# A change to a kernel

A Trainium2 kernel in Tile for eight cores. Each change is traced through the code before it is run; then its result is given, and at the end why.

## The inputs

From the reference program:

~~~python
D_MODEL = 1024
BATCH = 1
SEQ = 256
DEPTH = 2
DEC_BATCH = 1
DEC_SEQ = 512
PAST_LEN = 128
N_HEADS = 8
N_KV_HEADS = 2
HEAD_DIM = 128
GROUP = N_HEADS // N_KV_HEADS
ATTN_W = N_HEADS * HEAD_DIM
KV_W = N_KV_HEADS * HEAD_DIM
Q_BLOCK = 128
ROPE_THETA = 10000.0
ROPE_AXIS_DIM = HEAD_DIM // 2
GRID_W = 64
D_CONV = 1024
CONV_K = 31
N_BRANCH = 2
D_FF = -(-8 * D_MODEL // (3 * 256)) * 256
EPS = 1e-6
D_IN = ATTN_W + 2 * KV_W + 2 * D_CONV + N_BRANCH * D_MODEL
kernel_name = "hybrid_conv_axial_gqa_encoder"
_drawn_inputs = setup_float32
def setup_float32(seed: int = 0) -> dict:
    key = jax.random.key(0)
    ks = jax.random.split(key, 20)
    f32 = jnp.float32
    def nrm(k, shape, scale):
        return jax.random.normal(k, shape, f32) * scale
    def gain(k, shape):
        return 1.0 + 0.02 * jax.random.normal(k, shape, f32)
    return {
        "x_prompt": nrm(ks[0], (BATCH, SEQ, D_MODEL), 1.0),
        "x_sample": nrm(ks[1], (DEC_BATCH, DEC_SEQ, D_MODEL), 1.0),
        "g_mix": gain(ks[2], (DEPTH, D_MODEL)),
        "w_in": nrm(ks[3], (DEPTH, D_MODEL, D_IN), D_MODEL ** -0.5),
        "g_q": gain(ks[4], (DEPTH, HEAD_DIM)),
        "g_k": gain(ks[5], (DEPTH, HEAD_DIM)),
        "w_dw": nrm(ks[6], (DEPTH, CONV_K, D_CONV), CONV_K ** -0.5),
        "b_dw": nrm(ks[7], (DEPTH, D_CONV), 0.02),
        "ln_g": gain(ks[8], (DEPTH, D_CONV)),
        "ln_b": nrm(ks[9], (DEPTH, D_CONV), 0.02),
        "w_pw": nrm(ks[10], (DEPTH, D_CONV, D_MODEL), D_CONV ** -0.5),
        "b_gate": nrm(ks[11], (DEPTH, N_BRANCH * D_MODEL), 0.02),
        "w_out": nrm(ks[12], (DEPTH, D_MODEL, D_MODEL), D_MODEL ** -0.5),
        "g_ffn": gain(ks[13], (DEPTH, D_MODEL)),
        "w_gu": nrm(ks[14], (DEPTH, D_MODEL, 2 * D_FF), D_MODEL ** -0.5),
        "w_down": nrm(ks[15], (DEPTH, D_FF, D_MODEL), D_FF ** -0.5),
        "g_final": gain(ks[16], (D_MODEL,)),
    }
def setup_float32(seed=0):
    import zlib
    import numpy as np
    out = dict(_drawn_inputs(seed))
    spreads = {}
    factors = {'g_mix': 4.723,
     'g_q': 8.0,
     'g_k': 8.0,
     'b_dw': 2.964,
     'ln_g': 4.964,
     'ln_b': 5.701,
     'b_gate': 8.0,
     'g_ffn': 2.757,
     'g_final': 2.861}
    for name, (base, spread) in spreads.items():
        noise = np.random.default_rng([zlib.crc32(name.encode()), seed]).standard_normal(out[name].shape)
        drawn = base * np.exp(spread * noise) if base else spread * noise
        out[name] = __import__('jax').numpy.asarray(drawn.astype(out[name].dtype))
    for name, factor in factors.items():
        out[name] = (out[name] * factor).astype(out[name].dtype)
    return out
def setup_inputs():
    return {k: jnp.asarray(v).astype(jnp.bfloat16) for k, v in setup_float32(0).items()}
~~~

## The kernel

This version passes the check below.

~~~python
import numpy as np
import ml_dtypes
from concourse import mybir
import concourse.bass as bass
BF = mybir.dt.bfloat16
H = mybir.dt.float16
F32 = mybir.dt.float32
I32 = mybir.dt.int32
ALU = mybir.AluOpType
ACTF = mybir.ActivationFunctionType
AX = mybir.AxisListType
GROUPS = [list(range(8))]
ALL = ("core_a", "core_b", "hbm")
EPS = 1e-6
MAGIC = float(0x5F3759DF)
FSL = 352
def input_shard_spec():
    return {
        "x_prompt": (None, ALL, None),
        "x_sample": (None, ALL, None),
        "w_dw": (None, None, ALL),
        "b_dw": (None, ALL),
    }
def _tables():
    inv = 10000.0 ** (-np.arange(32, dtype=np.float64) / 32)
    t = np.arange(512)
    pos = np.stack([t // 64, t % 64], 0).astype(np.float64)
    cos = np.zeros((128, 512))
    sin = np.zeros((128, 512))
    rot = np.zeros((128, 128))
    for p in range(128):
        ax, half, f = p // 64, (p // 32) % 2, p % 32
        cos[p] = np.cos(pos[ax] * inv[f])
        sin[p] = np.sin(pos[ax] * inv[f])
        if half == 0:
            rot[p + 32, p] = -1.0
        else:
            rot[p - 32, p] = 1.0
    ident = np.eye(128)
    i32 = (np.arange(128)[:, None] % 32 == np.arange(32)[None, :]).astype(np.float64)
    bf = np.concatenate([ident, rot, i32], 1)
    return (
        np.stack([cos, sin], 1).astype(np.float32),
        bf.astype(ml_dtypes.bfloat16),
    )
TG = {"f": dict(tag="f", bufs=6), "h": dict(tag="h", bufs=6)}
class Stream:
    pass
def kernel(tc, ins, outs):
    nc = tc.nc
    pid = nc.partition_id()
    with (
        tc.sbuf_pool(name="const", bufs=1) as cp,
        tc.sbuf_pool(name="wts", bufs=1) as wp,
        tc.sbuf_pool(name="act", bufs=1) as ap_,
        tc.sbuf_pool(name="scr", bufs=1) as sp,
        tc.psum_pool(name="ps", bufs=8) as pp,
    ):
        _body(tc, nc, pid, ins, outs, cp, wp, ap_, sp, pp)
def _body(tc, nc, pid, ins, outs, cp, wp, ab, sp, pp):
    V, A, T = nc.vector, nc.scalar, nc.tensor
    def psum(shape, dt=F32):
        return pp.tile(shape, dt, name="psb", tag="psb")
    def bc(ap, shape):
        return ap.to_broadcast(shape)
    x0 = sp.tile([96, 1024], BF, name="x0", **TG["f"])
    nc.sync.dma_start(out=x0[0:64, :], in_=ins["x_sample"][0])
    nc.scalar.dma_start(out=x0[64:96, :], in_=ins["x_prompt"][0])
    rope_np, cb_np = _tables()
    cbt = nc.inline_tensor(cb_np, name="cb_tab")
    rpt = nc.inline_tensor(rope_np, name="rope_tab")
    cb = cp.tile([128, 288], BF, name="cb")
    nc.sync.dma_start(out=cb[:], in_=cbt[:, :])
    ident, rotm, i32r = cb[:, 0:128], cb[:, 128:256], cb[:, 256:288]
    vec = cp.tile([82, 128], BF, name="vec")
    row = 0
    rows = {}
    def vload(name, src, n):
        nonlocal row
        nc.scalar.dma_start(out=vec[row : row + n, :], in_=src)
        rows[name] = row
        row += n
    for nm in ("g_mix", "g_ffn", "ln_g", "ln_b"):
        vload(nm, ins[nm][:, :].rearrange("l (k p) -> (l k) p", p=128), 16)
    vload("g_final", ins["g_final"][:].rearrange("(k p) -> k p", p=128), 8)
    vload("b_dw", ins["b_dw"][:, :], 2)
    for l in range(2):
        vload(("bg", l), ins["b_gate"][l].rearrange("(t c) -> t c", t=2)[:, bass.ds(pid * 128, 128)], 2)
    vload("g_q", ins["g_q"][:, :], 2)
    vload("g_k", ins["g_k"][:, :], 2)
    W = [dict() for _ in range(2)]
    kp = lambda a: a.rearrange("(k p) c -> p k c", p=128)
    def load_in(l):
        wi = kp(ins["w_in"][l])
        w = wp.tile([128, 8, 5, 128], BF, name="w_proj")
        wkv = wp.tile([128, 8, 512], BF, name="w_kv")
        W[l]["proj"], W[l]["kv"] = w, wkv
        nc.sync.dma_start(out=wkv[:], in_=wi[:, :, 1024:1536])
        for j, off in ((1, 1536), (2, 2560), (0, 0), (3, 3584), (4, 4608)):
            nc.sync.dma_start(out=w[:, :, j, :], in_=wi[:, :, bass.ds(pid * 128 + off, 128)])
    def load_pwout(l):
        for nm in ("w_pw", "w_out"):
            w = wp.tile([128, 8, 1024], BF, name=nm)
            W[l][nm] = w
            for h in range(2):
                nc.sync.dma_start(out=w[:, 4 * h : 4 * h + 4, :], in_=kp(ins[nm][l])[:, 4 * h : 4 * h + 4, :])
    def load_gu(l):
        w = wp.tile([128, 8, 2, FSL], BF, name="w_gu")
        W[l]["gu"] = w
        for j in range(2):
            nc.sync.dma_start(out=w[:, :, j, :], in_=kp(ins["w_gu"][l])[:, :, bass.ds(pid * FSL + j * 2816, FSL)])
    def load_down(l):
        w = wp.tile([128, 8, 3, 1024], BF, name="w_down")
        W[l]["down"] = w
        src = ins["w_down"][l].rearrange("(r x) c -> r x c", x=FSL)
        for r in range(8):
            nc.sync.dma_start(out=w[:, r, 0:2, :], in_=src[r, 0:256, :].rearrange("(t p) c -> p t c", p=128))
        nc.sync.dma_start(out=w[0:96, :, 2, :], in_=src[:, 256:352, :].rearrange("r p c -> p r c"))
    load_in(0)
    rope = cp.tile([128, 2, 512], F32, name="rope")
    nc.sync.dma_start(out=rope[:], in_=rpt[:, :, :])
    cos, sin = rope[:, 0, :], rope[:, 1, :]
    ropk = {}
    for nm, n in (("S", 64), ("P", 32)):
        t = cp.tile([128, 2, n], F32, name="ropk" + nm)
        nc.scalar.dma_start(out=t[:], in_=rpt[:, :, bass.ds(pid * n, n)])
        ropk[nm] = t
    dwt = cp.tile([64, 128], BF, name="dwt")
    V.memset(dwt[:], 0.0)
    for l in range(2):
        for i in range(4):
            nq = 8 if i < 3 else 7
            nc.scalar.dma_start(
                out=dwt[l * 32 : l * 32 + 4 * nq, 32 * i : 32 * i + 32],
                in_=ins["w_dw"][l, 8 * i : 8 * i + nq, :].rearrange("q (j c) -> q j c", j=4),
            )
    load_pwout(0)
    load_gu(0)
    load_down(0)
    identh = cp.tile([128, 128], H, name="identh")
    V.tensor_copy(identh[:], ident)
    ones_d = cp.tile([128, 128], BF, name="ones_d")
    V.memset(ones_d[:], 1.0 / 1024)
    ones_h = cp.tile([128, 128], BF, name="ones_h")
    V.memset(ones_h[:], 0.5)
    ptv = psum([128, 82], BF)
    T.transpose(ptv[:], vec[:], ident[0:82, 0:82])
    vecs = cp.tile([128, 82], F32, name="vecs")
    V.tensor_copy(vecs[:], ptv[:])
    half = cp.tile([128, 4], F32, name="half")
    V.tensor_scalar(half[:], vecs[:, rows[("bg", 0)] : rows[("bg", 0)] + 4], 0.5, None, ALU.mult)
    ptw = psum([128, 64], BF)
    T.transpose(ptw[:], dwt[:], ident[0:64, 0:64])
    dwq = cp.tile([128, 64], F32, name="dwq")
    V.tensor_scalar(dwq[:], ptw[:], 0.5, None, ALU.mult)
    wconv, rgq, rgk = [], [], []
    for l in range(2):
        wc = cp.tile([128, 32, 32], BF, name=f"wconv{l}")
        V.tensor_tensor(
            wc[:],
            bc(dwq[:, l * 32 : l * 32 + 32].unsqueeze(2), [128, 32, 32]),
            bc(i32r.unsqueeze(1), [128, 32, 32]),
            ALU.mult,
        )
        wconv.append(wc)
        for lst, nm in ((rgq, "g_q"), (rgk, "g_k")):
            t = cp.tile([128, 128], BF, name=f"r{nm}{l}")
            V.tensor_scalar(t[:], rotm, vecs[:, rows[nm] + l : rows[nm] + l + 1], None, ALU.mult)
            lst.append(t)
    def vcol(nm, l, n=8):
        r = rows[nm] + (l * n if nm != "g_final" else 0)
        return vecs[:, r : r + n]
    streams = []
    ptx = psum([128, 8, 96], BF)
    for k in range(8):
        T.transpose(ptx[:, k, :], x0[:, k * 128 : (k + 1) * 128], ident[0:96, 0:96])
    for nm, n, off, oi in (("S", 64, 0, 1), ("P", 32, 64, 0)):
        s = Stream()
        s.nm, s.n, s.N, s.oi = nm, n, 8 * n, oi
        s.nt = s.N // 128
        s.x = ab.tile([128, 8, n], F32, name="x" + nm)
        V.tensor_copy(s.x[:], ptx[:, :, off : off + n])
        s.hs = ab.tile([128, 8, n], H, name="hs" + nm)
        s.agh = ab.tile([128, 8, 8, n], H, name="agh" + nm)
        s.zb = ab.tile([128, s.N + 2], H, name="zb" + nm)
        s.z4 = ab.tile([128, 4, s.N + 8], H, name="z4" + nm)
        nc.gpsimd.memset(s.zb[:], 0.0)
        nc.gpsimd.memset(s.z4[:], 0.0)
        s.zs = ab.tile([128, 8, n], H, name="zs" + nm)
        s.zr = ab.tile([128, 8, n], H, name="zr" + nm)
        s.fs = ab.tile([128, 8, 3, n], H, name="fs" + nm)
        nc.gpsimd.memset(s.fs[:], 0.0)
        streams.append(s)
    def rsqrt(x, shape, nm):
        y = sp.tile(shape, F32, name="rsy" + nm)
        u = sp.tile(shape, F32, name="rsu" + nm)
        V.tensor_scalar(y[:].bitcast(I32), x.bitcast(I32), -0.5, MAGIC, ALU.mult, ALU.add)
        for _ in range(2):
            V.scalar_tensor_tensor(u[:], y[:], -0.5, y[:], ALU.mult, ALU.mult)
            V.tensor_tensor(u[:], u[:], x, ALU.mult)
            V.scalar_tensor_tensor(y[:], u[:], 1.5, y[:], ALU.add, ALU.mult)
        return y
    def exchange(s, dst, src, pat, kind):
        with tc.collective(replica_groups=GROUPS, shared_outs=[dst[:]], sems=1, stream=s.nm) as cc:
            inc = cc.remote_dma_broadcast_einops(dst[:], src[:], remote_sem=cc.sems[0], **{kind: pat})
            cc.wait_inc(cc.sems[0], inc, acquire=[dst[:]])
    def a2a(s, dst, src):
        pat = "R p S f -> S p R f" if len(src.shape) == 3 else "R p S k f -> S p R k f"
        exchange(s, dst, src, pat, "rearrange")
    def rms(s, gcol, dst, lo=None):
        n = s.n
        sq = sp.tile([128, 8, n], BF, name="sq" + s.nm, **TG["h"])
        A.activation(sq[:], s.x[:], ACTF.Square)
        xg = sp.tile([128, 8, n], F32, name="xg" + s.nm, **TG["f"])
        V.tensor_tensor(xg[:], s.x[:], bc(gcol.unsqueeze(2), [128, 8, n]), ALU.mult)
        st = psum([128, n])
        for k in range(8):
            T.matmul(st[:], ones_d[:], sq[:, k, :], start=(k == 0), stop=(k == 7))
        ms = sp.tile([128, n], F32, name="ms" + s.nm)
        V.tensor_scalar(ms[:], st[:], EPS, None, ALU.add)
        r = rsqrt(ms[:], [128, n], s.nm)
        rb = bc(r[:].unsqueeze(1), [128, 8, n])
        if lo is None:
            V.tensor_tensor(dst[:], xg[:], rb, ALU.mult)
        else:
            V.tensor_tensor(xg[:], xg[:], rb, ALU.mult)
            A.activation(dst[:], xg[:], ACTF.Copy)
            V.tensor_tensor(lo[:], xg[:], dst[:], ALU.subtract)
    def norm_ag(s, gcol, split=False):
        s.hl = sp.tile([128, 8, s.n], H, name="hl" + s.nm, **TG["h"]) if split else None
        rms(s, gcol, s.hs, s.hl)
        exchange(s, s.agh, s.hs, "R p k f -> S p R k f", "repeat")
    def kv(s, l):
        n = s.n
        w = W[l]["kv"]
        s.kvs = ab.tile([128, 8, 3 if l == 0 else 2, n], H, name="kvs" + s.nm, tag="sx" + s.nm)
        s.agkv = ab.tile([128, 3 if l == 0 else 2, 8, n], H, name="agkv" + s.nm, tag="rx" + s.nm)
        ps = psum([128, 4, n])
        ns = 3 if l == 0 else 2
        for m in range(4):
            srcs = [s.hs, s.hl] if l == 0 and m < 2 else [s.hs]
            for i, h in enumerate(srcs):
                for k in range(8):
                    T.matmul(
                        ps[:, m, :], w[:, k, m * 128 : (m + 1) * 128], h[:, k, :],
                        start=(i == 0 and k == 0), stop=(i == len(srcs) - 1 and k == 7),
                    )
        kb = sp.tile([128, 2, n], H, name="kb" + s.nm)
        A.activation(kb[:], ps[:, 0:2, :], ACTF.Copy)
        ksq = sp.tile([128, 2, n], H, name="ksq" + s.nm)
        A.activation(ksq[:], ps[:, 0:2, :], ACTF.Square, scale=0.125)
        for g in range(2):
            A.activation(s.kvs[:, 4 * g : 4 * g + 4, 1, :], bc(ps[:, 2 + g : 3 + g, :], [128, 4, n]), ACTF.Copy)
        aux = psum([128, 2, 2, n])
        T.matmul(aux[:, 0, :, :], rgk[l][:], kb[:], start=True, stop=(l > 0))
        if l == 0:
            kbl = sp.tile([128, 2, n], H, name="kbl" + s.nm)
            V.tensor_tensor(kbl[:], ps[:, 0:2, :], kb[:], ALU.subtract)
            T.matmul(aux[:, 0, :, :], rgk[l][:], kbl[:], start=False, stop=True)
        T.matmul(aux[:, 1, :, :], ones_h[:], ksq[:], start=True, stop=True)
        ck = ropk[s.nm]
        t1 = sp.tile([128, 2, n], F32, name="kt1" + s.nm)
        t2 = sp.tile([128, 2, n], F32, name="kt2" + s.nm)
        gk = vecs[:, rows["g_k"] + l : rows["g_k"] + l + 1]
        V.scalar_tensor_tensor(t1[:], ps[:, 0:2, :], gk, bc(ck[:, 0:1, :], [128, 2, n]), ALU.mult, ALU.mult)
        V.tensor_tensor(t2[:], aux[:, 0, :, :], bc(ck[:, 1:2, :], [128, 2, n]), ALU.mult)
        V.tensor_tensor(t1[:], t1[:], t2[:], ALU.add)
        ms = sp.tile([128, 2, n], F32, name="kms" + s.nm)
        V.tensor_scalar(ms[:], aux[:, 1, :, :], EPS, None, ALU.add)
        r = rsqrt(ms[:], [128, 2, n], "k" + s.nm)
        if l == 0:
            V.tensor_tensor(t1[:], t1[:], r[:], ALU.mult)
            for g in range(2):
                d = s.kvs[:, 4 * g : 4 * g + 4, :, :]
                t1b = bc(t1[:, g : g + 1, :], [128, 4, n])
                A.activation(d[:, :, 0, :], t1b, ACTF.Copy)
                V.tensor_tensor(d[:, :, 2, :], t1b, d[:, :, 0, :], ALU.subtract)
        for g in range(2) if l > 0 else ():
            V.tensor_tensor(
                s.kvs[:, 4 * g : 4 * g + 4, 0, :],
                bc(t1[:, g : g + 1, :], [128, 4, n]),
                bc(r[:, g : g + 1, :], [128, 4, n]),
                ALU.mult,
            )
        exchange(s, s.agkv, s.kvs, "R p S k f -> S p k R f", "rearrange")
    def proj(s, l, j):
        ps = psum([128, s.N])
        w = W[l]["proj"]
        for k in range(8):
            T.matmul(ps[:], w[:, k, j, :], s.agh[:, :, k, :], start=(k == 0), stop=(k == 7))
        return ps
    def conv(s, l):
        N = s.N
        pg = proj(s, l, 2)
        th = sp.tile([128, N], F32, name="th" + s.nm, **TG["f"])
        A.activation(th[:], pg[:], ACTF.Tanh, scale=0.5)
        pa = proj(s, l, 1)
        V.scalar_tensor_tensor(s.zb[:, 1 : N + 1], th[:], 1.0, pa[:], ALU.add, ALU.mult)
        for i in range(4):
            d0 = max(0, 14 - 8 * i)
            s0 = d0 - 14 + 8 * i
            ln = min(N + 2 - s0, N + 8 - d0)
            for j in range(4):
                V.tensor_copy(
                    s.z4[32 * i : 32 * i + 32, j, d0 : d0 + ln], s.zb[32 * j : 32 * j + 32, s0 : s0 + ln]
                )
        pc = psum([128, N])
        for q in range(8):
            for j in range(4):
                T.matmul(
                    pc[32 * j : 32 * j + 32, :], wconv[l][:, q * 4 + j, :], s.z4[:, j, q : q + N],
                    start=(q == 0), stop=(q == 7),
                )
        b = rows["b_dw"] + l
        A.activation(s.zs[:].rearrange("p a b -> p (a b)"), pc[:], ACTF.Identity, bias=vecs[:, b : b + 1])
        a2a(s, s.zr, s.zs)
    def attn(s, l):
        N, nt = s.N, s.nt
        pq = proj(s, l, 0)
        qb = sp.tile([128, N], H, name="qb" + s.nm, **TG["h"])
        A.activation(qb[:], pq[:], ACTF.Copy)
        qs = sp.tile([128, N], H, name="qs" + s.nm, **TG["h"])
        A.activation(qs[:], pq[:], ACTF.Square, scale=0.125)
        t1 = sp.tile([128, N], F32, name="qt1" + s.nm, **TG["f"])
        gq = vecs[:, rows["g_q"] + l : rows["g_q"] + l + 1]
        V.scalar_tensor_tensor(t1[:], pq[:], gq, cos[:, 0:N], ALU.mult, ALU.mult)
        pr = psum([128, N])
        T.matmul(pr[:], rgq[l][:], qb[:], start=True, stop=(l > 0))
        if l == 0:
            qbl = sp.tile([128, N], H, name="qbl" + s.nm, **TG["h"])
            V.tensor_tensor(qbl[:], pq[:], qb[:], ALU.subtract)
            T.matmul(pr[:], rgq[l][:], qbl[:], start=False, stop=True)
        pst = psum([128, nt])
        for t in range(nt):
            T.matmul(pst[:, t : t + 1], qs[:, t * 128 : (t + 1) * 128], ones_h[:, 0:1], start=True, stop=True)
        t2 = sp.tile([128, N], F32, name="qt2" + s.nm, **TG["f"])
        V.tensor_tensor(t2[:], pr[:], sin[:, 0:N], ALU.mult)
        qr = sp.tile([128, N], H, name="qr" + s.nm, **TG["h"])
        if l > 0:
            V.tensor_tensor(qr[:], t1[:], t2[:], ALU.add)
        else:
            V.tensor_tensor(t1[:], t1[:], t2[:], ALU.add)
            A.activation(qr[:], t1[:], ACTF.Copy)
            ql = sp.tile([128, N], H, name="ql" + s.nm, **TG["h"])
            V.tensor_tensor(ql[:], t1[:], qr[:], ALU.subtract)
        ms = sp.tile([128, nt], F32, name="qms" + s.nm)
        V.tensor_scalar(ms[:], pst[:], EPS, None, ALU.add)
        r = rsqrt(ms[:], [128, nt], "q" + s.nm)
        rq = sp.tile([128, nt], F32, name="rq" + s.nm)
        V.tensor_scalar(rq[:], r[:], 128.0**-0.5, None, ALU.mult)
        pv = psum([128, nt, 128], H)
        per = 128 // s.n
        for t in range(nt):
            T.transpose(pv[:, t, :], s.agkv[:, 1, t * per : (t + 1) * per, :].rearrange("p a b -> p (a b)"), identh[:])
        v = sp.tile([128, nt, 128], H, name="v" + s.nm, **TG["h"])
        V.tensor_copy(v[:], pv[:])
        s.ys = ab.tile([128, 8, 2, s.n], H, name="ys" + s.nm, tag="sx" + s.nm)
        gates = []
        for j, b in ((3, 0), (4, 1)):
            pgt = proj(s, l, j)
            gt = sp.tile([128, N], F32, name=f"gt{b}{s.nm}", **TG["f"])
            A.activation(gt[:], pgt[:], ACTF.Tanh, scale=0.5, bias=half[:, 2 * l + b : 2 * l + b + 1])
            gates.append(gt)
        V.tensor_scalar(
            s.ys[:, :, 1, :], gates[1][:].rearrange("p (a b) -> p a b", a=8), 0.5, 0.5, ALU.mult, ALU.add
        )
        P = sp.tile([128, nt, N], H, name="P" + s.nm)
        sm = sp.tile([128, nt], F32, name="sm" + s.nm)
        nm = sp.tile([128, nt], F32, name="nm" + s.nm)
        nb = sp.tile([128, nt], F32, name="nb" + s.nm)
        rc = sp.tile([128, nt], F32, name="rc" + s.nm)
        dg = sp.tile([128, nt, 128], H, name="dg" + s.nm, **TG["h"])
        for t in range(nt):
            sc = psum([128, N])
            ts = slice(t * 128, (t + 1) * 128)
            T.matmul(sc[:], qr[:, ts], s.agkv[:, 0, :, :], start=True, stop=(l > 0))
            if l == 0:
                T.matmul(sc[:], qr[:, ts], s.agkv[:, 2, :, :], start=False, stop=False)
                T.matmul(sc[:], ql[:, ts], s.agkv[:, 0, :, :], start=False, stop=True)
            V.tensor_reduce(nm[:, t : t + 1], sc[:], AX.X, ALU.max, negate=True)
            V.tensor_tensor(nb[:, t : t + 1], nm[:, t : t + 1], rq[:, t : t + 1], ALU.mult)
            A.activation(
                P[:, t, :], sc[:], ACTF.Exp, bias=nb[:, t : t + 1], scale=rq[:, t : t + 1],
                accum_out=sm[:, t : t + 1],
            )
            V.reciprocal(rc[:, t : t + 1], sm[:, t : t + 1])
            V.tensor_scalar(dg[:, t, :], identh[:], rc[:, t : t + 1], 0.5, ALU.mult, ALU.mult)
        PT = sp.tile([128, nt, N], H, name="PT" + s.nm)
        for kt in range(nt):
            pt = psum([128, N])
            for t in range(nt):
                T.matmul(
                    pt[:, t * 128 : (t + 1) * 128], P[:, t, kt * 128 : (kt + 1) * 128], dg[:, t, :],
                    start=True, stop=True,
                )
            if kt % 2 == 0:
                V.tensor_copy(PT[:, kt, :], pt[:])
            else:
                A.activation(PT[:, kt, :], pt[:], ACTF.Copy)
        po = psum([128, N])
        for kt in range(nt):
            T.matmul(po[:], v[:, kt, :], PT[:, kt, :], start=(kt == 0), stop=(kt == nt - 1))
        V.scalar_tensor_tensor(
            s.ys[:, :, 0, :],
            gates[0][:].rearrange("p (a b) -> p a b", a=8),
            1.0,
            po[:].rearrange("p (a b) -> p a b", a=8),
            ALU.add,
            ALU.mult,
        )
        s.yr = ab.tile([128, 8, 2, s.n], H, name="yr" + s.nm, tag="rx" + s.nm)
        a2a(s, s.yr, s.ys)
    def mix(s, l):
        n = s.n
        sh = [128, 8, n]
        zsq = sp.tile(sh, BF, name="zsq" + s.nm, **TG["h"])
        A.activation(zsq[:], s.zr[:], ACTF.Square)
        st = psum([128, 2, n])
        for k in range(8):
            T.matmul(st[:, 0, :], ones_d[:], s.zr[:, k, :], start=(k == 0), stop=(k == 7))
        for k in range(8):
            T.matmul(st[:, 1, :], ones_d[:], zsq[:, k, :], start=(k == 0), stop=(k == 7))
        mu = sp.tile([128, n], F32, name="mu" + s.nm)
        V.tensor_copy(mu[:], st[:, 0, :])
        m2 = sp.tile([128, n], F32, name="m2" + s.nm)
        V.tensor_tensor(m2[:], mu[:], mu[:], ALU.mult)
        var = sp.tile([128, n], F32, name="var" + s.nm)
        V.scalar_tensor_tensor(var[:], st[:, 1, :], EPS, m2[:], ALU.add, ALU.subtract)
        V.tensor_scalar(var[:], var[:], EPS, None, ALU.max)
        xc = sp.tile(sh, F32, name="xc" + s.nm, **TG["f"])
        V.tensor_tensor(xc[:], s.zr[:], bc(mu[:].unsqueeze(1), sh), ALU.subtract)
        V.tensor_tensor(xc[:], xc[:], bc(vcol("ln_g", l).unsqueeze(2), sh), ALU.mult)
        r = rsqrt(var[:], [128, n], "l" + s.nm)
        V.tensor_tensor(xc[:], xc[:], bc(r[:].unsqueeze(1), sh), ALU.mult)
        V.tensor_tensor(xc[:], xc[:], bc(vcol("ln_b", l).unsqueeze(2), sh), ALU.add)
        th = sp.tile(sh, F32, name="lth" + s.nm, **TG["f"])
        A.activation(th[:], xc[:], ACTF.Tanh, scale=0.5)
        V.tensor_scalar(th[:], th[:], 0.5, 0.5, ALU.mult, ALU.add)
        sl = sp.tile(sh, H, name="sl" + s.nm, **TG["h"])
        V.tensor_tensor(sl[:], th[:], xc[:], ALU.mult)
        pc = psum(sh)
        w = W[l]["w_pw"]
        for m in range(8):
            for k in range(8):
                T.matmul(pc[:, m, :], w[:, k, m * 128 : (m + 1) * 128], sl[:, k, :], start=(k == 0), stop=(k == 7))
        y = sp.tile(sh, F32, name="y" + s.nm, **TG["f"])
        V.tensor_tensor(y[:], pc[:], s.yr[:, :, 1, :], ALU.mult)
        yb = sp.tile(sh, H, name="yb" + s.nm, **TG["h"])
        V.tensor_tensor(yb[:], y[:], s.yr[:, :, 0, :], ALU.add)
        po = psum(sh)
        w = W[l]["w_out"]
        for m in range(8):
            for k in range(8):
                T.matmul(po[:, m, :], w[:, k, m * 128 : (m + 1) * 128], yb[:, k, :], start=(k == 0), stop=(k == 7))
        V.tensor_tensor(s.x[:], s.x[:], po[:], ALU.add)
        norm_ag(s, vcol("g_ffn", l))
    def ffn_up(s, l):
        N = s.N
        w = W[l]["gu"]
        for m in range(3):
            c0, cn = m * 128, (128 if m < 2 else 96)
            pss = []
            for j in range(2):
                ps = psum([128, N])
                for k in range(8):
                    T.matmul(ps[0:cn, :], w[:, k, j, c0 : c0 + cn], s.agh[:, :, k, :], start=(k == 0), stop=(k == 7))
                pss.append(ps)
            pg, pu = pss
            th = sp.tile([128, N], F32, name="fth" + s.nm, **TG["f"])
            A.activation(th[0:cn, :], pg[0:cn, :], ACTF.Tanh, scale=0.5)
            V.tensor_scalar(th[0:cn, :], th[0:cn, :], 0.5, 0.5, ALU.mult, ALU.add)
            V.tensor_tensor(th[0:cn, :], th[0:cn, :], pg[0:cn, :], ALU.mult)
            V.tensor_tensor(
                s.fs[0:cn, :, m, :],
                th[0:cn, :].rearrange("p (a b) -> p a b", a=8),
                pu[0:cn, :].rearrange("p (a b) -> p a b", a=8),
                ALU.mult,
            )
        s.fr = ab.tile([128, 8, 3, s.n], H, name="fr" + s.nm, tag="rx" + s.nm)
        a2a(s, s.fr, s.fs)
    def ffn_down(s, l):
        n = s.n
        w = W[l]["down"]
        pd = psum([128, 8, n])
        for m in range(8):
            i = 0
            for r in range(8):
                for t in range(3):
                    kk = 128 if t < 2 else 96
                    T.matmul(
                        pd[:, m, :], w[0:kk, r, t, m * 128 : (m + 1) * 128], s.fr[0:kk, r, t, :],
                        start=(i == 0), stop=(i == 23),
                    )
                    i += 1
        V.tensor_tensor(s.x[:], s.x[:], pd[:], ALU.add)
    def final(s):
        n = s.n
        fo = sp.tile([128, 8, n], BF, name="fo" + s.nm, **TG["h"])
        rms(s, vcol("g_final", 0), fo)
        pt = psum([n, 8, 128], BF)
        for k in range(8):
            T.transpose(pt[:, k, :], fo[:, k, :], ident)
        ob = sp.tile([n, 1024], BF, name="ob" + s.nm, **TG["f"])
        A.activation(ob[:], pt[:].rearrange("p a b -> p (a b)"), ACTF.Copy)
        og = wp.tile([n, 8, 1024], BF, name="og" + s.nm, tag="w_pw" if n == 64 else "w_kv")
        exchange(s, og, ob, "R p c -> S p R c", "repeat")
        dst = outs[s.oi][0].rearrange("(r p) c -> p r c", p=n)
        nc.sync.dma_start(out=dst[:, 0:4, :], in_=og[:, 0:4, :])
        nc.scalar.dma_start(out=dst[:, 4:8, :], in_=og[:, 4:8, :])
    for s in streams:
        norm_ag(s, vcol("g_mix", 0), split=True)
    for l in range(2):
        for s in streams:
            kv(s, l)
        for s in streams:
            conv(s, l)
        for s in streams:
            attn(s, l)
        if l == 0:
            load_in(1)
        for s in streams:
            mix(s, l)
        if l == 0:
            load_pwout(1)
        for s in streams:
            ffn_up(s, l)
        if l == 0:
            load_gu(1)
        for s in streams:
            ffn_down(s, l)
            if l == 0:
                norm_ag(s, vcol("g_mix", 1))
            else:
                final(s)
        if l == 0:
            load_down(1)
~~~

## The check

Each version is built for the chip and then run in the instruction-level simulator with its race detector on. The run must end, and the outputs must be finite and agree with the reference within bounds. A version can fail by a data race, a semaphore race, a deadlock, NaN or inf, wrong values, a read of memory that it has not written, or a refusal by the build. The simulator fills memory that was never written with NaN and refuses most reads of bytes that still belong to an earlier tile. Tile gives a tile its slot at its first write; tiles of one tag take their slots in the order in which the code first writes them, while other ready work may be reordered; a deadlock over slots is found when the kernel is built.

## Change 1, to the kernel above

~~~diff
--- before.py
+++ after.py
@@ -72,7 +72,7 @@
     cb = cp.tile([128, 288], BF, name="cb")
     nc.sync.dma_start(out=cb[:], in_=cbt[:, :])
     ident, rotm, i32r = cb[:, 0:128], cb[:, 128:256], cb[:, 256:288]
-    vec = cp.tile([82, 128], BF, name="vec")
+    vec = sp.tile([82, 128], BF, name="vec", **TG["h"])
     row = 0
     rows = {}
     def vload(name, src, n):
@@ -88,35 +88,55 @@
         vload(("bg", l), ins["b_gate"][l].rearrange("(t c) -> t c", t=2)[:, bass.ds(pid * 128, 128)], 2)
     vload("g_q", ins["g_q"][:, :], 2)
     vload("g_k", ins["g_k"][:, :], 2)
+    chain = []
+    def bulk(out, in_, after=None):
+        d = nc.sync.dma_start(out=out, in_=in_)
+        deps = chain[-2:-1] + ([after] if after is not None else [])
+        for o in deps:
+            tc.add_manual_dep(
+                d.ins, o.ins.name,
+                mybir.DependencyInfo(mybir.DependencyClass.Sync, mybir.DependencyReason.DATA), reason="pace",
+            )
+        chain.append(d)
     W = [dict() for _ in range(2)]
     kp = lambda a: a.rearrange("(k p) c -> p k c", p=128)
-    def load_in(l):
+    def load_in(l, js, after=None):
         wi = kp(ins["w_in"][l])
-        w = wp.tile([128, 8, 5, 128], BF, name="w_proj")
-        wkv = wp.tile([128, 8, 512], BF, name="w_kv")
-        W[l]["proj"], W[l]["kv"] = w, wkv
-        nc.sync.dma_start(out=wkv[:], in_=wi[:, :, 1024:1536])
-        for j, off in ((1, 1536), (2, 2560), (0, 0), (3, 3584), (4, 4608)):
-            nc.sync.dma_start(out=w[:, :, j, :], in_=wi[:, :, bass.ds(pid * 128 + off, 128)])
-    def load_pwout(l):
+        if "proj" not in W[l]:
+            W[l]["proj"] = wp.tile([128, 8, 5, 128], BF, name="w_proj")
+            W[l]["kv"] = wp.tile([128, 8, 512], BF, name="w_kv")
+        w, wkv = W[l]["proj"], W[l]["kv"]
+        for j in js:
+            if j == "kv":
+                for h in range(2):
+                    bulk(wkv[:, 4 * h : 4 * h + 4, :], wi[:, 4 * h : 4 * h + 4, 1024:1536], after)
+            else:
+                off = (0, 1536, 2560, 3584, 4608)[j]
+                bulk(w[:, :, j, :], wi[:, :, bass.ds(pid * 128 + off, 128)], after)
+    def load_pwout(l, after=None):
         for nm in ("w_pw", "w_out"):
             w = wp.tile([128, 8, 1024], BF, name=nm)
             W[l][nm] = w
-            for h in range(2):
-                nc.sync.dma_start(out=w[:, 4 * h : 4 * h + 4, :], in_=kp(ins[nm][l])[:, 4 * h : 4 * h + 4, :])
-    def load_gu(l):
+            for h in range(4):
+                bulk(w[:, 2 * h : 2 * h + 2, :], kp(ins[nm][l])[:, 2 * h : 2 * h + 2, :], after)
+    def load_gu(l, after=None):
         w = wp.tile([128, 8, 2, FSL], BF, name="w_gu")
         W[l]["gu"] = w
-        for j in range(2):
-            nc.sync.dma_start(out=w[:, :, j, :], in_=kp(ins["w_gu"][l])[:, :, bass.ds(pid * FSL + j * 2816, FSL)])
-    def load_down(l):
+        for h in range(2):
+            for j in range(2):
+                bulk(
+                    w[:, 4 * h : 4 * h + 4, j, :],
+                    kp(ins["w_gu"][l])[:, 4 * h : 4 * h + 4, bass.ds(pid * FSL + j * 2816, FSL)], after,
+                )
+    def load_down(l, after=None):
         w = wp.tile([128, 8, 3, 1024], BF, name="w_down")
         W[l]["down"] = w
         src = ins["w_down"][l].rearrange("(r x) c -> r x c", x=FSL)
         for r in range(8):
-            nc.sync.dma_start(out=w[:, r, 0:2, :], in_=src[r, 0:256, :].rearrange("(t p) c -> p t c", p=128))
-        nc.sync.dma_start(out=w[0:96, :, 2, :], in_=src[:, 256:352, :].rearrange("r p c -> p r c"))
-    load_in(0)
+            bulk(w[:, r, 0:2, :], src[r, 0:256, :].rearrange("(t p) c -> p t c", p=128), after)
+            if r % 2:
+                bulk(w[0:96, r - 1 : r + 1, 2, :], src[r - 1 : r + 1, 256:352, :].rearrange("r p c -> p r c"), after)
+    load_in(0, [2, 1, "kv"])
     rope = cp.tile([128, 2, 512], F32, name="rope")
     nc.sync.dma_start(out=rope[:], in_=rpt[:, :, :])
     cos, sin = rope[:, 0, :], rope[:, 1, :]
@@ -125,7 +145,7 @@
         t = cp.tile([128, 2, n], F32, name="ropk" + nm)
         nc.scalar.dma_start(out=t[:], in_=rpt[:, :, bass.ds(pid * n, n)])
         ropk[nm] = t
-    dwt = cp.tile([64, 128], BF, name="dwt")
+    dwt = sp.tile([64, 128], BF, name="dwt", **TG["h"])
     V.memset(dwt[:], 0.0)
     for l in range(2):
         for i in range(4):
@@ -134,9 +154,6 @@
                 out=dwt[l * 32 : l * 32 + 4 * nq, 32 * i : 32 * i + 32],
                 in_=ins["w_dw"][l, 8 * i : 8 * i + nq, :].rearrange("q (j c) -> q j c", j=4),
             )
-    load_pwout(0)
-    load_gu(0)
-    load_down(0)
     identh = cp.tile([128, 128], H, name="identh")
     V.tensor_copy(identh[:], ident)
     ones_d = cp.tile([128, 128], BF, name="ones_d")
@@ -170,6 +187,12 @@
     def vcol(nm, l, n=8):
         r = rows[nm] + (l * n if nm != "g_final" else 0)
         return vecs[:, r : r + n]
+    lng, lnb = {}, {}
+    def expand_ln(l):
+        for lst, nm in ((lng, "ln_g"), (lnb, "ln_b")):
+            t = sp.tile([128, 8, 64], H, name=f"{nm}x")
+            A.activation(t[:], bc(vcol(nm, l).unsqueeze(2), [128, 8, 64]), ACTF.Copy)
+            lst[l] = t
     streams = []
     ptx = psum([128, 8, 96], BF)
     for k in range(8):
@@ -191,15 +214,19 @@
         s.fs = ab.tile([128, 8, 3, n], H, name="fs" + nm)
         nc.gpsimd.memset(s.fs[:], 0.0)
         streams.append(s)
-    def rsqrt(x, shape, nm):
+    def rsqrt(x, shape, nm, dt=None):
         y = sp.tile(shape, F32, name="rsy" + nm)
         u = sp.tile(shape, F32, name="rsu" + nm)
         V.tensor_scalar(y[:].bitcast(I32), x.bitcast(I32), -0.5, MAGIC, ALU.mult, ALU.add)
-        for _ in range(2):
+        for it in range(2):
             V.scalar_tensor_tensor(u[:], y[:], -0.5, y[:], ALU.mult, ALU.mult)
             V.tensor_tensor(u[:], u[:], x, ALU.mult)
-            V.scalar_tensor_tensor(y[:], u[:], 1.5, y[:], ALU.add, ALU.mult)
-        return y
+            if it == 1 and dt is not None:
+                yo = sp.tile(shape, dt, name="rso" + nm)
+            else:
+                yo = y
+            V.scalar_tensor_tensor(yo[:], u[:], 1.5, y[:], ALU.add, ALU.mult)
+        return yo
     def exchange(s, dst, src, pat, kind):
         with tc.collective(replica_groups=GROUPS, shared_outs=[dst[:]], sems=1, stream=s.nm) as cc:
             inc = cc.remote_dma_broadcast_einops(dst[:], src[:], remote_sem=cc.sems[0], **{kind: pat})
@@ -221,10 +248,10 @@
         r = rsqrt(ms[:], [128, n], s.nm)
         rb = bc(r[:].unsqueeze(1), [128, 8, n])
         if lo is None:
-            V.tensor_tensor(dst[:], xg[:], rb, ALU.mult)
+            s.mark_h = V.tensor_tensor(dst[:], xg[:], rb, ALU.mult)
         else:
             V.tensor_tensor(xg[:], xg[:], rb, ALU.mult)
-            A.activation(dst[:], xg[:], ACTF.Copy)
+            s.mark_h = A.activation(dst[:], xg[:], ACTF.Copy)
             V.tensor_tensor(lo[:], xg[:], dst[:], ALU.subtract)
     def norm_ag(s, gcol, split=False):
         s.hl = sp.tile([128, 8, s.n], H, name="hl" + s.nm, **TG["h"]) if split else None
@@ -295,15 +322,18 @@
         th = sp.tile([128, N], F32, name="th" + s.nm, **TG["f"])
         A.activation(th[:], pg[:], ACTF.Tanh, scale=0.5)
         pa = proj(s, l, 1)
-        V.scalar_tensor_tensor(s.zb[:, 1 : N + 1], th[:], 1.0, pa[:], ALU.add, ALU.mult)
+        s.mark_z = V.scalar_tensor_tensor(s.zb[:, 1 : N + 1], th[:], 1.0, pa[:], ALU.add, ALU.mult)
         for i in range(4):
             d0 = max(0, 14 - 8 * i)
             s0 = d0 - 14 + 8 * i
             ln = min(N + 2 - s0, N + 8 - d0)
             for j in range(4):
-                V.tensor_copy(
-                    s.z4[32 * i : 32 * i + 32, j, d0 : d0 + ln], s.zb[32 * j : 32 * j + 32, s0 : s0 + ln]
-                )
+                dst = s.z4[32 * i : 32 * i + 32, j, d0 : d0 + ln]
+                src = s.zb[32 * j : 32 * j + 32, s0 : s0 + ln]
+                if i == 3:
+                    A.activation(dst, src, ACTF.Copy)
+                else:
+                    V.tensor_copy(dst, src)
         pc = psum([128, N])
         for q in range(8):
             for j in range(4):
@@ -356,14 +386,17 @@
         V.tensor_copy(v[:], pv[:])
         s.ys = ab.tile([128, 8, 2, s.n], H, name="ys" + s.nm, tag="sx" + s.nm)
         gates = []
+        s.attn_core = lambda: attn_core(s, l, qr, ql if l == 0 else None, rq, v, gates)
         for j, b in ((3, 0), (4, 1)):
             pgt = proj(s, l, j)
             gt = sp.tile([128, N], F32, name=f"gt{b}{s.nm}", **TG["f"])
             A.activation(gt[:], pgt[:], ACTF.Tanh, scale=0.5, bias=half[:, 2 * l + b : 2 * l + b + 1])
             gates.append(gt)
         V.tensor_scalar(
-            s.ys[:, :, 1, :], gates[1][:].rearrange("p (a b) -> p a b", a=8), 0.5, 0.5, ALU.mult, ALU.add
+            s.ys[:, :, 1, :], gates[1][:].rearrange("p (a b) -> p a b", a=8), 0.25, 0.25, ALU.mult, ALU.add
         )
+    def attn_core(s, l, qr, ql, rq, v, gates):
+        N, nt = s.N, s.nt
         P = sp.tile([128, nt, N], H, name="P" + s.nm)
         sm = sp.tile([128, nt], F32, name="sm" + s.nm)
         nm = sp.tile([128, nt], F32, name="nm" + s.nm)
@@ -393,7 +426,7 @@
                     pt[:, t * 128 : (t + 1) * 128], P[:, t, kt * 128 : (kt + 1) * 128], dg[:, t, :],
                     start=True, stop=True,
                 )
-            if kt % 2 == 0:
+            if kt == 0:
                 V.tensor_copy(PT[:, kt, :], pt[:])
             else:
                 A.activation(PT[:, kt, :], pt[:], ACTF.Copy)
@@ -420,30 +453,33 @@
             T.matmul(st[:, 0, :], ones_d[:], s.zr[:, k, :], start=(k == 0), stop=(k == 7))
         for k in range(8):
             T.matmul(st[:, 1, :], ones_d[:], zsq[:, k, :], start=(k == 0), stop=(k == 7))
-        mu = sp.tile([128, n], F32, name="mu" + s.nm)
+        mu = sp.tile([128, n], H, name="mu" + s.nm)
         V.tensor_copy(mu[:], st[:, 0, :])
         m2 = sp.tile([128, n], F32, name="m2" + s.nm)
-        V.tensor_tensor(m2[:], mu[:], mu[:], ALU.mult)
+        A.activation(m2[:], st[:, 0, :], ACTF.Square)
+        xc = sp.tile(sh, H, name="xc" + s.nm, **TG["h"])
+        V.tensor_tensor(xc[:], s.zr[:], bc(mu[:].unsqueeze(1), sh), ALU.subtract)
         var = sp.tile([128, n], F32, name="var" + s.nm)
         V.scalar_tensor_tensor(var[:], st[:, 1, :], EPS, m2[:], ALU.add, ALU.subtract)
         V.tensor_scalar(var[:], var[:], EPS, None, ALU.max)
-        xc = sp.tile(sh, F32, name="xc" + s.nm, **TG["f"])
-        V.tensor_tensor(xc[:], s.zr[:], bc(mu[:].unsqueeze(1), sh), ALU.subtract)
-        V.tensor_tensor(xc[:], xc[:], bc(vcol("ln_g", l).unsqueeze(2), sh), ALU.mult)
-        r = rsqrt(var[:], [128, n], "l" + s.nm)
+        V.tensor_tensor(xc[:], xc[:], lng[l][:, :, 0:n], ALU.mult)
+        r = rsqrt(var[:], [128, n], "l" + s.nm, H)
         V.tensor_tensor(xc[:], xc[:], bc(r[:].unsqueeze(1), sh), ALU.mult)
-        V.tensor_tensor(xc[:], xc[:], bc(vcol("ln_b", l).unsqueeze(2), sh), ALU.add)
-        th = sp.tile(sh, F32, name="lth" + s.nm, **TG["f"])
+        V.tensor_tensor(xc[:], xc[:], lnb[l][:, :, 0:n], ALU.add)
+        th = sp.tile(sh, H, name="lth" + s.nm, **TG["h"])
         A.activation(th[:], xc[:], ACTF.Tanh, scale=0.5)
-        V.tensor_scalar(th[:], th[:], 0.5, 0.5, ALU.mult, ALU.add)
         sl = sp.tile(sh, H, name="sl" + s.nm, **TG["h"])
-        V.tensor_tensor(sl[:], th[:], xc[:], ALU.mult)
-        pc = psum(sh)
+        V.scalar_tensor_tensor(sl[:], th[:], 1.0, xc[:], ALU.add, ALU.mult)
+        pc = s.pc = psum(sh)
         w = W[l]["w_pw"]
         for m in range(8):
             for k in range(8):
                 T.matmul(pc[:, m, :], w[:, k, m * 128 : (m + 1) * 128], sl[:, k, :], start=(k == 0), stop=(k == 7))
-        y = sp.tile(sh, F32, name="y" + s.nm, **TG["f"])
+    def mix_b(s, l):
+        n = s.n
+        sh = [128, 8, n]
+        pc = s.pc
+        y = sp.tile(sh, H, name="y" + s.nm, **TG["h"])
         V.tensor_tensor(y[:], pc[:], s.yr[:, :, 1, :], ALU.mult)
         yb = sp.tile(sh, H, name="yb" + s.nm, **TG["h"])
         V.tensor_tensor(yb[:], y[:], s.yr[:, :, 0, :], ALU.add)
@@ -468,12 +504,13 @@
             pg, pu = pss
             th = sp.tile([128, N], F32, name="fth" + s.nm, **TG["f"])
             A.activation(th[0:cn, :], pg[0:cn, :], ACTF.Tanh, scale=0.5)
-            V.tensor_scalar(th[0:cn, :], th[0:cn, :], 0.5, 0.5, ALU.mult, ALU.add)
-            V.tensor_tensor(th[0:cn, :], th[0:cn, :], pg[0:cn, :], ALU.mult)
-            V.tensor_tensor(
+            V.scalar_tensor_tensor(th[0:cn, :], th[0:cn, :], 1.0, pg[0:cn, :], ALU.add, ALU.mult)
+            V.scalar_tensor_tensor(
                 s.fs[0:cn, :, m, :],
                 th[0:cn, :].rearrange("p (a b) -> p a b", a=8),
+                0.5,
                 pu[0:cn, :].rearrange("p (a b) -> p a b", a=8),
+                ALU.mult,
                 ALU.mult,
             )
         s.fr = ab.tile([128, 8, 3, s.n], H, name="fr" + s.nm, tag="rx" + s.nm)
@@ -507,20 +544,25 @@
         dst = outs[s.oi][0].rearrange("(r p) c -> p r c", p=n)
         nc.sync.dma_start(out=dst[:, 0:4, :], in_=og[:, 0:4, :])
         nc.scalar.dma_start(out=dst[:, 4:8, :], in_=og[:, 4:8, :])
+    S, P = streams
     for s in streams:
         norm_ag(s, vcol("g_mix", 0), split=True)
+    load_in(0, [0, 3, 4], after=S.mark_h)
     for l in range(2):
+        expand_ln(l)
         for s in streams:
             kv(s, l)
-        for s in streams:
             conv(s, l)
-        for s in streams:
+            if l == 0 and s is S:
+                load_pwout(0, after=s.mark_z)
+                load_gu(0)
+                load_down(0)
             attn(s, l)
+            mix(s, l)
+            s.attn_core()
+            mix_b(s, l)
         if l == 0:
-            load_in(1)
-        for s in streams:
-            mix(s, l)
-        if l == 0:
+            load_in(1, [2, 1, "kv", 0, 3, 4])
             load_pwout(1)
         for s in streams:
             ffn_up(s, l)
~~~

### Trace

1. The diff, hunk by hunk.
   - `vec` moves from pool `cp` to `sp`, tag "h" (6 slots).
   - `bulk` replaces the plain weight loads. Each load gets a manual dependency on the load two before it, and optionally on `after`. The loads are cut into smaller pieces.
   - `dwt` moves to tag "h", and the early `load_pwout/gu/down(0)` calls go.
   - `expand_ln` writes `ln_gx` and `ln_bx`, fp16 [128,8,64].
   - `rsqrt` may write an fp16 `rso` at its last step.
   - `mark_h` and `mark_z` keep instruction handles.
   - The i == 3 conv copies move to ScalarE.
   - `attn` is split, with `attn_core` deferred through a lambda. The second gate is scaled by 0.25.
   - PT copies for kt > 0 go to ScalarE.
   - `mix` runs in fp16. `xc` and `lth` move from tag "f" to "h", and so does `y`. `mix_b` is split off.
   - `ffn_up` folds its sigmoid factors.
   - The main loop now runs kv, conv, attn, mix, attn_core and mix_b for S, then for P.

2. Weight pieces: does every byte still get written? For w_in, "kv" covers 4h..4h+4 for h = 0, 1. Offsets (0, 1536, 2560, 3584, 4608) match the old pairs for j = 0..4, and the calls cover [2,1,kv] and then [0,3,4]. w_pw and w_out go in four parts of 2. w_gu takes h by j. w_down loads r = 0..7, and at odd r (1, 3, 5, 7) the tail pairs 0:2, 2:4, 4:6, 6:8. All bytes are covered.

3. Can the pacing close a cycle? `chain[-2:-1]` names the last load but one, always earlier. The `after` of [0,3,4] is `S.mark_h`, which needs x0, vec, cb and the statistics matmul, none of which is a later bulk load. `mark_z` needs w_proj j = 2 and 1, which are in the first call. No cycle here.

4. Values in `mix`: the old sl was (0.5·tanh + 0.5)·xc, and the new one is (tanh + 1)·xc, twice that. The gate held 0.5·t + 0.5 and now holds 0.25·t + 0.25, half of it. The product `pc * yr[:, :, 1, :]` is unchanged. In `ffn_up`, (t+1)·pg and then ·0.5·pu equals the old form. The fp16 chain rounds more, but `mu` and `rso` have moderate magnitudes. The factors balance.

5. Operand legality: the i == 3 copy reads zb partitions 32j and writes z4 partitions 96..127 on ScalarE, SBUF to SBUF, with both starts on quadrants. `m2` squares PSUM on ScalarE. `scalar_tensor_tensor` with th and pg has one PSUM input; the second form has th in SBUF and pu in PSUM, also one. The Trainium skill's PSUM page allows a VectorE instruction one tensor input from PSUM, so these hold.

6. Setup users of tag "h": `vec` is released after its transpose and `dwt` after its own. Each is at most 256 bytes per partition, against a 1024-byte slot. Both precede sq and hl in write order, so they drain. The added space is about 2 KiB for `ln_gx/ln_bx` plus a few hundred bytes, partly offset. Small growth.

7. Tag "h" in the new loop order, at l = 0. Which tiles outlive their stage? Before the loop, `norm_ag(..., split=True)` runs for S and for P, so `hlS` and `hlP` each take a slot. `hlS` is freed by kv(S). `hlP` is read by `srcs = [s.hs, s.hl]` in kv(P), which now stands after all of mix_b(S). In the old order both kv calls came before conv.

8. attn(S) at l = 0 writes, in order, qb, qs, qbl, qr, ql, v. qb and qbl end with the pr matmuls, and qs with pst. `qr`, `ql` and `v` are now read only in attn_core: `T.matmul(sc[:], qr[:, ts], ...)`, `T.matmul(sc[:], ql[:, ts], ...)` and `T.matmul(po[:], v[:, kt, :], ...)`. At v the live set is hlP, qr, ql, v, plus any of the first three not yet finished, which have no further obstacle. Up to here at most 6 are needed.

9. mix(S) comes before attn_core(S). First writes in tag "h":
   - zsq: hlP, qr, ql, v, zsq = 5.
   - xc: at most 6, counting zsq, which ends at the st matmuls.
   - lth: takes zsq's slot. Live: hlP, qr, ql, v, xc, lth = 6.
   - sl: written by `V.scalar_tensor_tensor(sl[:], th[:], 1.0, xc[:], ALU.add, ALU.mult)`, which itself reads lth and xc. Neither can be freed before it, so a seventh slot is needed and only 6 exist.

10. Can one of the other four be freed early by reordering? kv(P) takes no new tag "h" or "f" tile: kb, ksq, kbl, kt1 and kt2 have their own tags, and its inputs hsP, hlP and w_kv are ready. Its matmuls, however, first write `ps = psum([128, 4, n])`, tag "psb". All PSUM tiles share that tag, and tiles of one tag are first written in code order. The `pc` of mix(S) stands earlier in that order, and its first write is `T.matmul(pc[:, m, :], w[...], sl[:, k, :], ...)`, which needs sl. So kv(P) cannot write its ps before sl exists, and hlP stays.

11. The same test for qr, ql and v: their readers write `sc` and later `po` of attn_core(S), also "psb" tiles that follow `pc`. They too wait behind sl. Hence sl waits for a slot; the slot waits for kv(P) or attn_core(S); both wait for pc; pc waits for sl. The cycle is closed and does not depend on timing.

12. Is the count too high? `split=True` applies to P as well as S, and kv reads hl for m < 2 at l == 0, so hlP is real. `ql` is allocated in the l == 0 branch. `TG["h"]` still says `bufs=6`. xc is one tile updated in place until the Tanh and sl. At l = 1 neither hl nor ql exists: qr, v, xc, lth, sl = 5, which would fit. The failure is confined to the first layer's S pass.

13. Tag "f" beside it: gt0 stays live until attn_core and gt1 only until the ys write, while mix takes no "f" tile now. That tag drains.

14. Weighing: arithmetic, coverage and operand rules came out clean. The slot cycle at `sl` for stream S, layer 0, is certain on every schedule and is met while the kernel is built, before any run. The forecast is a deadlock over the six "h" slots.

Verdict before the run: it deadlocks (chance of passing: 4 in 100).

### Result

The version deadlocked.

~~~text
concourse.bass_interp.DeadlockException: Deadlock detected!
Tile ln_gx_1953 (needed by I-1954, InstActivation from kernel.py::194) is waiting for a slot of tag 'ln_gx' (without tag= or offset=, a tile's tag is its name) of pool 'scr' (bufs=1); all of that tag's slots are held by ln_gx_284.
Tile ln_bx_1955 (needed by I-1956, InstActivation from kernel.py::194) is waiting for a slot of tag 'ln_bx' (without tag= or offset=, a tile's tag is its name) of pool 'scr' (bufs=1); all of that tag's slots are held by ln_bx_286.
Tile yrS_738 (needed by I-739, InstRemoteDMABroadcastHostgenTriggerAnt from kernel.py::231) is waiting for a slot of tag 'rxS' of pool 'act' (bufs=1); all of that tag's slots are held by agkvS_289.
Tile w_proj_1328 (needed by I-1330, InstDMACopy from kernel.py::93) is waiting for a slot of tag 'w_proj' (without tag= or offset=, a tile's tag is its name) of pool 'wts' (bufs=1); all of that tag's slots are held by w_proj_132.
Tile slS_598 (needed by I-599, InstTensorScalarPtr from kernel.py::472) is waiting for a slot of tag 'h' of pool 'scr' (bufs=6); all of that tag's slots are held by hlP_248, lthS_596, qlS_509, qrS_506, vS_529, xcS_578.
If the tiles on a line above must be live at the same time, raise bufs= for their tag or give some of them another tag.
Core 0, ins I-601, InstMatmult from kernel.py::477 deadlocked waiting for instruction I-599, InstTensorScalarPtr from kernel.py::472 to complete in instruction I-601
Core 0, ins I-602, InstMatmult from kernel.py::477 deadlocked waiting for instruction I-599, InstTensorScalarPtr from kernel.py::472 to complete in instruction I-602
Core 0, ins I-602, InstMatmult from kernel.py::477 deadlocked waiting for instruction I-601, InstMatmult from kernel.py::477 to start in instruction I-602
Core 0, ins I-603, InstMatmult from kernel.py::477 deadlocked waiting for instruction I-602, InstMatmult from kernel.py::477 to start in instruction I-603
[cut]
~~~

## Trying a fix

Steps 9 to 11 found this cycle: `slS_598` needs a seventh "h" slot beside `hlP_248`, `qrS_506`, `qlS_509`, `vS_529`, `xcS_578` and `lthS_596`. `lthS_596` dies in the very instruction that writes sl, so sl can take over its bytes; other places cost space or the stream order.

~~~diff
--- before.py
+++ after.py
@@ -469,5 +469,5 @@
         th = sp.tile(sh, H, name="lth" + s.nm, **TG["h"])
         A.activation(th[:], xc[:], ACTF.Tanh, scale=0.5)
-        sl = sp.tile(sh, H, name="sl" + s.nm, **TG["h"])
+        sl = th
         V.scalar_tensor_tensor(sl[:], th[:], 1.0, xc[:], ALU.add, ALU.mult)
         pc = s.pc = psum(sh)
~~~

The product is written over th, same shape and dtype, element on element, so mix(S) peaks at six: hlP, qr, ql, v, xc, lth. The pc matmuls then free th, and dg fits. No space is added, which matters: the pools sum to about 207.8 KiB of roughly 208 by hand count. The ln_gx, w_proj and rxS lines should drain with sl. What remains is the fp16 rounding in mix, not tested yet. Chance of passing: 80 in 100.

The patched version passed the check.

The run confirms that reusing th for sl removes the slot cycle, and that no second fault shows in the check; the patched version was not run on a chip. The patch cures the fault and gives up only sl's own tile, keeping the new stage order. The hand total of 207.8 KiB is not proven, only that the build fits. The try said that other places cost space or the stream order, which is too broad: xc has the same shape and dtype as sl and is also read last in that instruction, so writing the product over xc would cost neither. Another place to mend is the loop: kv of both streams before conv would free hlP and make sl the sixth tile.

## Why change 1 failed

The rule that decides is the check's: tiles of one tag are first written in code order, so a reader that would free a slot cannot run while its own PSUM tile stands behind one that waits for that slot. In the passing kernel before the change, both kv calls came before conv, attention ended before mix, and xc and lth were in tag "f".

On a chip. The build stops while the instructions are being ordered, so no program exists and nothing reaches a chip.

The trace in hindsight. The forecast was right, and steps 9 to 11 decided it. Step 12's recount holds too: layer 1 needs 5, and P's pass in layer 0 needs qr, ql, v, xc, lth, sl, which is 6. One clause of step 8 is false: `qr` is not read only in attn_core, since `V.tensor_tensor(ql[:], t1[:], qr[:], ALU.subtract)` in attn reads it as well. Its last reads are still in attn_core, so the count stands. The patched version also ran the code that steps 2 to 5 and 13 judge, and its pass shows no fault there: the fp16 chain of mix stays within the bounds, and tag "f" drains.

To carry over. When a change moves one stage between a tile's write and its last read, or retags tiles, list the tiles of that tag live at each first write, those of the other stream included. Then check whether every reader that would free a slot also waits, through another tag's first-write order, for the tile that wants it. Where an elementwise result has the shape and dtype of an input that it reads last, writing it in place needs no further slot.
